# A change to a kernel

A Trainium2 kernel in raw Bass. Each change is traced through the code before it is run; then its result is given, and at the end why.

## The inputs

From the reference program:

~~~python
D_MODEL = 1024
BATCH = 1
SEQ = 1024
DEPTH = 2
DEC_BATCH = 8
DEC_SEQ = 4
PAST_LEN = 8192
PAGE_SIZE = 128
N_MIXERS = 2
BRANCH = D_MODEL
HEAD_DIM = 128
N_HEADS = BRANCH // HEAD_DIM
HEAD_DK = HEAD_DIM
HEAD_DV = HEAD_DIM
CONV_W = 3
HGRN_CHUNK = 64
N_CONV_LAYERS = (DEPTH + 1) // 2
N_HGRN_LAYERS = DEPTH // 2
RMS_EPS = 1e-6
LOG_F_FLOOR = -20.0
kernel_name = "hybrid_shortconv_hgrn2_decode_step"
_drawn_inputs = setup_inputs
def setup_inputs(seed: int = 0) -> dict:
    key = jax.random.key(seed)
    ks = jax.random.split(key, 11)
    E = BRANCH
    return {
        "x_prompt": jax.random.normal(ks[0], (BATCH, SEQ, D_MODEL), jnp.float32),
        "x_sample": jax.random.normal(ks[1], (DEC_BATCH, DEC_SEQ, D_MODEL), jnp.float32),
        "state_conv": jax.random.normal(ks[2], (N_CONV_LAYERS, DEC_BATCH, CONV_W - 1, E), jnp.float32),
        "state_hgrn": 0.5 * jax.random.normal(ks[3], (N_HGRN_LAYERS, DEC_BATCH, N_HEADS, HEAD_DK, HEAD_DV), jnp.float32),
        "norm_pre": 1.0 + 0.05 * jax.random.normal(ks[4], (DEPTH, D_MODEL), jnp.float32),
        "w_in": jax.random.normal(ks[5], (DEPTH, D_MODEL, 4 * E), jnp.float32) * D_MODEL ** -0.5,
        "conv_w": jax.random.normal(ks[6], (N_CONV_LAYERS, CONV_W, E), jnp.float32) * CONV_W ** -0.5,
        "hgrn_lb_logits": 0.5 * jax.random.normal(ks[7], (N_HGRN_LAYERS, E), jnp.float32),
        "hgrn_onorm": 1.0 + 0.05 * jax.random.normal(ks[8], (N_HGRN_LAYERS, HEAD_DV), jnp.float32),
        "w_out": jax.random.normal(ks[9], (DEPTH, E, D_MODEL), jnp.float32) * E ** -0.5,
        "norm_post": 1.0 + 0.05 * jax.random.normal(ks[10], (DEPTH, D_MODEL), jnp.float32),
    }
def setup_inputs(seed=0):
    import zlib
    import numpy as np
    out = dict(_drawn_inputs(seed))
    spreads = {}
    factors = {}
    for name, (base, spread) in spreads.items():
        noise = np.random.default_rng([zlib.crc32(name.encode()), seed]).standard_normal(out[name].shape)
        drawn = base * np.exp(spread * noise) if base else spread * noise
        out[name] = __import__('jax').numpy.asarray(drawn.astype(out[name].dtype))
    for name, factor in factors.items():
        out[name] = (out[name] * factor).astype(out[name].dtype)
    return out
~~~

## The kernel

This version passes the check below. Parts that the changes do not touch are left out, as marked.

~~~python
from contextlib import ExitStack
import concourse.bass as bass
from concourse import mybir
F32 = mybir.dt.float32
F32R = mybir.dt.float32r
U8 = mybir.dt.uint8
ALU = mybir.AluOpType
ACT = mybir.ActivationFunctionType
AX = mybir.AxisListType
P = 128
HP = P // 2
D = 1024
KT = D // P
NP = 1024
NB, NS = 8, 4
NSAMP = NB * NS
T = NP + NSAMP
CH = T // 3
# ... lines 19 to 27 left out
MASKED = (8, 16)
TT = CK + 1
# ... lines 30 to 32 left out
HT, QT = T // 2, T // 4
NQ = 4
KH = KT // 2
# ... lines 36 to 40 left out
class Events:
    def __init__(self, sem, names, last=None):
        self.sem, self.names = sem, list(names)
        self.index = {n: k for k, n in enumerate(self.names)}
        self.last = {n: k for k, n in enumerate(last)} if last else self.index
        self.cursor = 0
    def now(self, name):
        round_, k = divmod(self.cursor, len(self.names))
        index = self.last if round_ >= WRITTEN - 1 else self.index
        assert index[name] == k, (name, k)
        self.cursor += 1
        return self.sem
    def many(self, *names):
        for n in names:
            self.now(n)
        return self.sem, len(names)
    def at(self, round_, name):
        index = self.last if isinstance(round_, int) and round_ == KT - 1 else self.index
        return round_ * len(self.names) + index[name] + 1
def build(nc, x_prompt, x_sample, state_conv, state_hgrn, norm_pre, w_in, conv_w, lb_logits, onorm,
          w_out, norm_post, y_prompt, y_sample, conv_p, conv_s, hgrn_p, hgrn_s):
    ctx = ExitStack()
    with ctx:
        def sb(name, shape, dt=F32):
            return ctx.enter_context(nc.sbuf_tensor(name, shape, dt))
        def sem(name):
            return ctx.enter_context(nc.semaphore(name))
        REG = 2 * KT * T
        SLOT = 2 * KH * HT
        reg_a = sb("reg_a", [P, REG], F32R)
        reg_b_at = nc.sbuf_base
        reg_b = sb("reg_b", [P, REG], F32R)
        ARENA = 11800
        arena_at = nc.sbuf_base
        arena = sb("arena", [P, ARENA])
# ... lines 76 to 84 left out
        B_OP = {"m1": operand(reg_a, 0), "m2": operand(reg_a, 1), "m6": operand(reg_a, 2), "m7": operand(reg_a, 3),
                "m5": operand(reg_b, 0), "m4": operand(reg_b, 1), "m3": operand(reg_b, 2)}
        o_raw = nc.alloc_sbuf_tensor_at("o_raw", [P, KT * T], F32, offset=reg_b_at + 4 * 3 * SLOT)
        h_raw = o_raw[:, :].rearrange("p (k t) -> p k t", k=KT)
        def wout_tile(reg, m):
            if m < 2:
                return [wsplit[:, m, i].rearrange("p k c -> p (k c)") for i in range(2)]
            at = 2 * (m - 2) * D
            return [reg[:, at + i * D:at + (i + 1) * D] for i in range(2)]
        ident = sb("ident", [P, P])
        cst = sb("cst", [P, 65])
        PRE, POST, CW, LBL, ONRM = 0, 2 * KT, 4 * KT, 7 * KT, 8 * KT
# ... lines 97 to 101 left out
        bmask = sb("bmask", [P, NB])
        small = sb("small", [P, 48])
        class Plan:
            def __init__(self, at=0):
                self.at = at
            def take(self, n):
                self.at += n
                assert self.at <= ARENA, self.at
                return arena[:, self.at - n:self.at]
        pl = Plan(SLOT)
# ... lines 112 to 121 stand in the diff
        pl = Plan(WORK)
        UL = 2 + NP
        c_u = pl.take(UL + NB * (NS + 2))
        c_acc = pl.take(T)
        c_m1 = pl.take(HT)
        c_gate = pl.take(T)
        c_w = pl.take(3)
        c_s3 = pl.take(KH * P)
        RING = 3 * 2 * KH * P
        ring_at = ARENA - RING
        pl.take(ring_at - pl.at)
        ring = pl.take(RING)
        LAST_P = 2 * KT
        last_s, last_p = ring[:, 0:P], ring[0:LAST_P, P:2 * P]
        w_ring = nc.alloc_sbuf_tensor_at("w_ring", [P, RING], F32R, offset=arena_at + 4 * ring_at)
        def w_block(name):
            i = PRODUCTS.index(name)
            n = 2 * KH * P
# ... lines 140 to 143 left out
            v = v.rearrange("p (s k c) -> p s k c", s=2, k=KH)
            return [v[:, s] for s in range(2)]
        A11, A12, A21, A22 = wraw[:, 1, 0:KH], wraw[:, 1, KH:], wraw[:, 0, 0:KH], wraw[:, 0, KH:]
        S3 = c_s3.rearrange("p (k c) -> p k c", k=KH)
        A_RAW = {"m1": A11, "m2": A12, "m6": A11, "m7": S3, "m5": A21, "m4": A22, "m3": A12}
        pl = Plan()
# ... lines 150 to 174 left out
        def rows_at(at):
            return arena[:, at:at + D]
        o_x = [rows_at(i * D) for i in range(3)]
        o_n = [rows_at((3 + i) * D) for i in range(2)]
        o_t = rows_at(5 * D + 224 + T)
        o_g = rows_at(8 * T + 64)
        o_tr = [rows_at(8 * T + 64 + (1 + i) * D) for i in range(2)]
        assert 8 * T + 64 + 3 * D <= ARENA
        def raw_tile(ap):
            return ap.rearrange("p (k c) -> p k c", k=KT)
        out1_top = nc.alloc_sbuf_tensor_at("w_out1_raw", [P, 4 * D], F32, offset=reg_b_at + 4 * 3 * SLOT)
        OUT1_RAW = (wraw[:, 0], wraw[:, 1], *[raw_tile(out1_top[:, i * D:(i + 1) * D]) for i in range(4)],
                    raw_tile(rows_at(5 * D)), raw_tile(rows_at(5 * D + 224 + T + D)))
        TOP_A = 12 * D
        out2_top = nc.alloc_sbuf_tensor_at("w_out2_raw", [P, 4 * D + 2 * QD], F32, offset=reg_b_at - 4 * REG + 4 * TOP_A)
        OUT2_AGAIN = (*[raw_tile(out2_top[:, i * D:(i + 1) * D]) for i in range(4)], *[raw_tile(r) for r in o_tr],
                      wraw[:, 0], wraw[:, 1])
        smp_o = sb("smp_o", [P, KT * NSAMP])
        smp_x = (arena[:, 6 * D:6 * D + QD], out2_top[:, 4 * D:4 * D + QD])
        smp_g = (o_tr[1][:, 0:QD], out2_top[:, 4 * D + QD:])
        smp_h = o_tr[1][:, QD:2 * QD]
        smp_t, smp_n = r_tt[:, 0:QD], r_tt[:, QD:2 * QD]
        same_row = r_os
        def o_part(i, half):
            rows = (wraw[:, 0].rearrange("p k c -> p (k c)"), wraw[:, 1].rearrange("p k c -> p (k c)"), r_q, r_vr)[i]
# ... lines 200 to 207 stand in the diff
        proj_done = sem("proj_done")
        bank_free = [sem(f"bank_free{i}") for i in range(4)]
        pool_ev = Events(sem("pool_ev"), ["id0", "id"] + [f"m{m}{s}" for m in MASKED for s in "abc"]
# ... lines 211 to 220 stand in the diff
        eps_set = sem("eps_set")
        K_PE, K_DVE, K_ACT = sem("const_pe"), sem("const_dve"), sem("const_act")
        F_ACT = Events(sem("first_act"), [f"g{q}" for q in range(NQ)])
        F_DVE = Events(sem("first_dve"), ["st", "cw", "a0", "a1", "a2", "last", "o"])
        W_HI = Events(sem("block_hi"), PRODUCTS)
        W_LO = Events(sem("block_lo"), ["s3", "s1", "m1", "m2", "s2", "s4", "m6", "m7", "m5", "m4", "m3"])
        M_PE = Events(sem("block_product"), [f"{m}{q}" for m in PRODUCTS for q in range(2)])
        C_ACT = Events(sem("conv_act"), [f"{s}{side}{q}" for side in "ab" for s in ("m1", "u2", "m7") for q in range(2)]
                       + ["g1", "g0"])
        PAIR = [f"c{x}{{}}{q}" for x in ("11", "22", "21") for q in range(2)]
        C_DVE = Events(sem("conv_dve"), [n.format("a") for n in PAIR] + ["u0", "u10", "u11", "st", "cw", "a0", "a1", "a2", "last"]
                       + [n.format("b") for n in PAIR[0:2]] + ["acc0"] + [n.format("b") for n in PAIR[2:]])
        O_DVE = Events(sem("conv_out_dve"), ["acc10", "acc11", "oz", "o"])
# ... lines 234 to 236 left out
        A_PO = Events(sem("out_act"), ["s0", "s1", "sd1", "sq", "sd2"])
        V_PO = Events(sem("out_dve"), ["t0", "ms", "t1", "rs", "x1", "rs2", "xn"])
        P_TR = Events(sem("turn_pe"), ["ta", "tb"])
        V_TR = Events(sem("turn_dve"), ["ga", "gb", "lo"])
        A_TR = Events(sem("turn_act"), ["hi"])
        A_P2 = Events(sem("out2_act"), ["s0", "s1", "sd1"])
        V_P2 = Events(sem("out2_dve"), ["t0", "ms", "t1", "rs", "x"])
        first_half_x = sem("first_half_x")
        Q_PE = [Events(sem("sample_pe"), ["y", "n1", "n2", "tr"]), Events(sem("sample2_pe"), ["y", "n1"])]
        Q_ACT = [Events(sem("sample_act"), ["sq", "sd", "sq2", "sd2", "hi"]), Events(sem("sample2_act"), ["sq", "sd"])]
        Q_DVE = [Events(sem("sample_dve"), ["t", "rs", "x", "rs2", "xn", "g", "lo"]),
                 Events(sem("sample2_dve"), ["t", "rs", "x"])]
# ... lines 249 to 253 left out
        V_Y = Events(sem("out2_sum"), ["y0", "y1"])
        q_sig, z_sig = sem("q_sig"), sem("z_sig")
        PR = Events(sem("rec_pe"), ["vt", "kst", "dg", "L8", "os", "us", "L16", "L64", "L32", "kt", "u", "o0", "o1"],
# ... lines 257 to 259 left out
        VR = Events(sem("rec_dve"), GATED + ["u2", "w4", "u4", "qb", "k3c", "kl", "as", "w8", "u8", "w16", "u16", "am", "w32", "c8",
# ... lines 261 to 263 left out
        AR = Events(sem("rec_act"), ["gc", "vh", "vt", "sv", "kts", "qr", "kr", "os", "sqs", "q32", "k32", "kt", "sq0", "sq1", "sd"],
# ... lines 265 to 267 left out
        E_ACT = Events(sem("last_head_act"), ["fa", "k", "qc"])
# ... lines 269 to 291 left out
        OUT_RAW = (wraw[:, 0], wraw[:, 1], *[r[:, 0:D].rearrange("p (k c) -> p k c", k=KT) for r in (r_q, r_vr, r_f)],
                   wraw[:, 0], wraw[:, 1], r_q[:, 0:D].rearrange("p (k c) -> p k c", k=KT))
# ... lines 294 to 300 left out
        def store_sample(engine, q):
            cols, own = quarter(q)
            engine.dma_start(y_sample.rearrange("b s d -> (b s) d")[:, cols], smp_x[1][own, :]).then_inc(smp_out, 16)
        VALUE_BANK = 3
        FIRST = ((0, 0), (0, 1), (1, 0), (1, 1), (0, 2), (1, 2), (2, 0), (2, 1), (2, 2))
        block = ctx.enter_context(nc.Block())
        @block.sync
        def _(sp):
            def load_w(n, src, slot, half, guard=True):
                if guard:
                    sp.wait_ge(w_lo, n - 1)
                sp.dma_start(wraw[:, slot], src).then_inc(w_in_s[slot], 16)
# ... lines 313 to 333 stand in the diff
            def load_pair(n, side, first=False):
                p = 2 * n + side
                for slot, t in ((0, 1 + 2 * side), (1, 2 * side)):
                    src = wsrc(w_in[0], n * P + (P + COL0[t]))
                    if first:
                        sp.wait_ge(w_lo, 3 + slot)
                    else:
                        sp.wait_ge(W_LO.sem, W_LO.at(p - 1, ("m4", "m3")[slot]))
# ... lines 342 to 352 left out
            def load_x(i):
                if i >= 3:
                    sp.wait_ge(V_PO.sem, V_PO.at(i - 3, "xn"))
# ... lines 356 to 359 left out
            for k in range(KT):
                if k < 2:
                    sp.wait_ge(W_LO.sem, W_LO.at(LASTP, ("m4", "m3")[k]))
# ... lines 363 to 368 left out
            for q in range(4):
                cols, own = quarter(q)
                sp.dma_start(smp_x[0][own, :], sample_x_rows(x_sample)[:, cols]).then_inc(smp_x_in[0], 16)
                sp.dma_start(smp_g[0][own, :], norm_post[0:1, cols].broadcast_to([NSAMP, QD])).then_inc(smp_g_in[0], 16)
# ... lines 373 to 377 left out
            sp.dma_start(o_g, norm_post[0:1, :].broadcast_to([P, D])).then_inc(g_in, 16)
            QC, FC, VC, ZC = 0, D, 2 * D, 3 * D
            for i in range(CK):
                if i == 0:
# ... lines 382 to 387 left out
                    for q in range(4):
                        cols, own = quarter(q)
                        sp.dma_start(x1_dram[NP:T, cols], smp_x[0][own, :]).then_inc(smp_kept, 16)
# ... lines 391 to 418 left out
            for q in range(4):
                cols, own = quarter(q)
# ... lines 421 to 464 left out
        def _(pool):
            pool.memset(ident[:, :], 0.0).then_inc(pool_ev.now("id0"), 1)
            pool.wait_ge(pool_ev.sem, pool_ev.at(0, "id0"))
            pool.affine_select(out=ident[:, :], in_=ident[:, :], compare_op=ALU.not_equal, fill=1.0, base=0,
                               pattern=[[-1, P]], channel_multiplier=1).then_inc(pool_ev.now("id"), 1)
            for i, m in enumerate(MASKED):
# ... lines 471 to 473 left out
                pool.memset(scr, 1.0).then_inc(pool_ev.now(f"m{m}a"), 1)
                pool.wait_ge(pool_ev.sem, pool_ev.at(0, f"m{m}a"))
                pool.affine_select(out=v, in_=v, compare_op=ALU.is_ge, fill=0.0, base=0,
                                   pattern=[[-2 * m, nb], [0, m]], channel_multiplier=1).then_inc(pool_ev.now(f"m{m}b"), 1)
                pool.wait_ge(pool_ev.sem, pool_ev.at(0, f"m{m}b"))
                pool.affine_select(out=v, in_=v, compare_op=ALU.is_ge, fill=0.0, base=m - 1,
                                   pattern=[[2 * m, nb], [0, m]], channel_multiplier=-1).then_inc(pool_ev.now(f"m{m}c"), 1)
            for g in range(3):
                own = bmask[g * NSAMP:(g + 1) * NSAMP, :]
                pool.memset(own, 1.0).then_inc(pool_ev.now(f"b{g}a"), 1)
                pool.wait_ge(pool_ev.sem, pool_ev.at(0, f"b{g}a"))
                pool.affine_select(out=own, in_=own, compare_op=ALU.is_ge, fill=0.0, base=0,
                                   pattern=[[-NS, NB]], channel_multiplier=1).then_inc(pool_ev.now(f"b{g}b"), 1)
                pool.wait_ge(pool_ev.sem, pool_ev.at(0, f"b{g}b"))
                pool.affine_select(out=own, in_=own, compare_op=ALU.is_ge, fill=0.0, base=NS - 1,
                                   pattern=[[NS, NB]], channel_multiplier=-1).then_inc(pool_ev.now(f"b{g}c"), 1)
            pool.wait_ge(pool_ev.sem, pool_ev.at(0, "b2c"))
            for scr, n, blk, ev in ((st_m8, P, B8, "d"), (st_m4[0:NSAMP, :], NSAMP, B4, "e")):
                pool.memset(scr, 1.0).then_inc(pool_ev.now(ev + "0"), 1)
                pool.wait_ge(pool_ev.sem, pool_ev.at(0, ev + "0"))
                v = scr.rearrange("p (b r) -> p b r", r=blk)
                pool.affine_select(out=v, in_=v, compare_op=ALU.is_ge, fill=0.0, base=0,
                                   pattern=[[-blk, n // blk], [0, blk]], channel_multiplier=1).then_inc(pool_ev.now(ev + "1"), 1)
                pool.wait_ge(pool_ev.sem, pool_ev.at(0, ev + "1"))
                pool.affine_select(out=v, in_=v, compare_op=ALU.is_ge, fill=0.0, base=0,
                                   pattern=[[blk, n // blk], [1, blk]], channel_multiplier=-1).then_inc(pool_ev.now(ev + "2"), 1)
            pool.memset(r_qb[:, :], 0.0).then_inc(pool_ev.now("qb0"), 1)
            pool.memset(r_as[:, :], 0.0).then_inc(pool_ev.now("as0"), 1)
# ... lines 502 to 504 left out
                    pool.wait_ge(ot_done, h)
                ones = arena[:, 0:2 * T].rearrange("p (g b n) -> p g b n", g=2, n=B8)[:, :, :, B4 - 1]
                pool.memset(ones, 1.0).then_inc(pool_one, 1)
                pool.wait_ge(VR.sem, VR.at(h, "kq"))
                pool.memset(r_am, 0.0).then_inc(am_zero, 1)
            for h in range(KT):
                set_places(h)
# ... lines 512 to 527 stand in the diff
                pe.wait_ge(S_DN.sem, S_DN.at(i, "xn"))
                if i >= 2:
                    pe.wait_ge(S_DT.sem, S_DT.at(i - 2, "tb"))
# ... lines 531 to 538 stand in the diff
                for k in range(KT):
                    rhs = [s[:, k, c * CH:(c + 1) * CH] for s in src]
                    for i, (wi, hi) in enumerate(((0, 0), (1, 0), (0, 1))):
                        mm = nc.tensor.matmul(bank[b][:, 0:CH], w[wi][:, k, :], rhs[hi],
                                              start=(k == 0 and i == 0), stop=(k == KT - 1 and i == 2))
                mm.then_inc(proj_done, 1)
            def slot(i):
                return [wsplit[:, i, 0], wsplit[:, i, 1]]
            def first_group(g):
# ... lines 548 to 575 stand in the diff
                w = w_block(name)
                for q in range(2):
                    guards(q)
                    for k in range(KH):
                        for i, (wi, hi) in enumerate(((0, 0), (1, 0), (0, 1))):
                            mm = nc.tensor.matmul(bank[banks[q]][:, 0:QT], w[wi][:, k, :],
                                                  B_OP[name][hi][:, k, q * QT:(q + 1) * QT],
                                                  start=(start and k == 0 and i == 0),
                                                  stop=(k == KH - 1 and i == 2), skip_group_check=not start)
                    mm.then_inc(M_PE.now(f"{name}{q}"), 1)
            def pair_products(j, side, first=False):
# ... lines 587 to 589 left out
                def x_free(q):
# ... lines 591 to 595 left out
                    elif side == 0:
                        if q:
                            pe.wait_ge(bank_free[3], emptied(NQ))
                    else:
                        pe.wait_ge(bank_free[q], emptied(NQ))
                def y_free(q):
# ... lines 602 to 605 left out
                    else:
                        pe.wait_ge(bank_free[2], emptied(NQ))
# ... lines 608 to 616 left out
                block_product(p, "m6", X, False, lambda q: pe.wait_ge(C_ACT.sem, C_ACT.at(j - 1, f"m1{s}{q}")))
# ... lines 618 to 623 left out
                block_product(p, "m4", Z_BANKS, False, lambda q: pe.wait_ge(C_ACT.sem, C_ACT.at(j - 1, f"m7{s}{q}")))
                block_product(p, "m3", X, False, lambda q: pe.wait_ge(C_DVE.sem, C_DVE.at(j - 1, f"c22{s}{q}")))
# ... lines 626 to 632 left out
            nc.tensor.transpose(bank[6][:, 0:P], c_last[:, LAST_P:], ident[:, :]).then_inc(tail_pe, 1)
            nc.tensor.transpose(bank[7][0:LAST_P, 0:P], c_last[:, 0:LAST_P], ident[:, :]).then_inc(tail_pe, 1)
            o0 = planes(reg_a)
            def sample_products(layer, b, raws):
                for k in range(KT):
                    for q in range(4):
                        cols, own = quarter(q)
# ... lines 640 to 656 left out
            def turn_rows(i):
                r = rows_of(i)
                pe.wait_ge(V_PO.sem, V_PO.at(i, "xn"))
# ... lines 660 to 663 left out
                for half, name in enumerate(("ta", "tb")):
                    for k in range(4):
                        kk = half * 4 + k
# ... lines 667 to 700 left out
            pe.wait_ge(Q_DVE[0].sem, Q_DVE[0].at(0, "xn"))
# ... lines 702 to 719 left out
            def level(h, m, b, keys_of=r_K, queries_of=r_Q, packed=None):
                b = bank[b]
                if m >= 32:
                    for c in range(CK):
                        rows, cols = slice(c % 2 * HP, (c % 2 + 1) * HP), slice(c * HP, (c + 1) * HP)
# ... lines 725 to 728 left out
                        dst = cols if packed is None else slice(packed + c // 2 * HP, packed + (c // 2 + 1) * HP)
# ... lines 730 to 773 left out
            def rec(h, s, last, final=False):
# ... lines 775 to 828 left out
                elif s == 10:
                    pe.wait_ge(VR.sem, VR.at(h, f"s{CK - 1}"))
                    for c in range(CK):
                        dst = bank[3 + c // 4][:, tokens(c % 4)]
# ... lines 833 to 844 left out
                    pe.wait_ge(V_TR.sem, V_TR.at((2, 5, 7)[c], "lo"))
                    if c == NCH - 1:
                        pe.wait_ge(Q_DVE[0].sem, Q_DVE[0].at(0, "lo"))
# ... lines 848 to 937 left out
            for n, i in enumerate(ORDER2):
# ... lines 939 to 952 left out
                if n == 0:
                    pe.wait_ge(o_lo, KT)
                    pe.wait_ge(w_lo, NW3 + KT)
# ... lines 956 to 959 left out
            sample_norm(1, 2 * (SAMPLE2 % 4) + 1, 0, "n1", "sq")
        @block.scalar
        def _(act):
            A = nc.scalar.activation
            def split_hi(s, half, used, dst=None):
                act.wait_ge(w_in_s[s], (half + LOADED2) * 16)
                act.wait_ge(proj_done, used)
# ... lines 967 to 976 stand in the diff
                  scale=1.0 / D).then_inc(S_AN.now("sd"), 1)
            def first_hi(t):
                act.wait_ge(w_in_s[t % 2], 16 * (t // 2 + 1))
                if t >= 2:
# ... lines 981 to 991 stand in the diff
                b = (0, 2)[q % 2]
                a, e = q * QT, min((q + 1) * QT, NP)
                ins = A(c_u[:, 2 + a:2 + e], bank[b][:, 0:e - a], ACT.Copy)
                if q == NQ - 1:
                    ins = A(us[:, :, 2:], bank[b][:, e - a:QT].rearrange("p (b s) -> p b s", b=NB), ACT.Copy)
# ... lines 997 to 1018 stand in the diff
            def sums_hi(name, event, dst):
                act.wait_ge(T_DVE.sem, T_DVE.at(0, event))
                kk, tt = {"t1": (0, 0), "t3": (0, 1), "t2": (1, 1), "t4": (1, 0)}[event]
                if event == "t4":
                    act.wait_ge(proj_done, 4 * NQ)
                A(B_OP[dst][0], h_raw[:, kk * KH:(kk + 1) * KH, tt * HT:(tt + 1) * HT],
                  ACT.Copy).then_inc(T_ACT.now(name), 1)
            def block_hi(p, name, first=False):
                if name == "m1":
                    act.wait_ge(w_in_s[1], 16 * p + 48)
                elif name == "m4":
                    act.wait_ge(w_in_s[0], 16 * p + 48)
                elif name in ("m6", "m7", "m5", "m3"):
                    act.wait_ge(W_LO.sem, W_LO.at(p, {"m6": "s2", "m7": "s3", "m5": "s1", "m3": "s4"}[name]))
                if not first:
                    act.wait_ge(M_PE.sem, M_PE.at(p - 1, f"{name}1"))
                elif name in ("m1", "m2"):
                    act.wait_ge(proj_done, 3 * NQ)
                elif name in ("m6", "m7"):
                    act.wait_ge(proj_done, 4 * NQ)
                A(w_block(name)[0], A_RAW[name], ACT.Copy).then_inc(W_HI.now(name), 1)
            first_hi(2)
            sums_hi("h5", "t1", "m5")
            sums_hi("h7", "t3", "m7")
            first_hi(3)
# ... lines 1044 to 1046 left out
            for q in range(NQ):
                act.wait_ge(proj_done, 3 * NQ + q + 1)
                A(c_gate[:, q * QT:(q + 1) * QT], bank[J0_BANK[q]][:, 0:QT], ACT.Sigmoid).then_inc(F_ACT.now(f"g{q}"), 1)
            for name in PRODUCTS[2:]:
                block_hi(0, name, True)
            def move(j, what, s, banks, product, dst, guard):
                p = 2 * j - 2 + "ab".index(s)
                for q in range(2):
# ... lines 1055 to 1057 left out
                    A(dst[:, q * QT:(q + 1) * QT], bank[banks[q]][:, 0:QT], ACT.Copy).then_inc(C_ACT.now(f"{what}{s}{q}"), 1)
# ... lines 1059 to 1162 left out
                    act.wait_ge(P_TR.sem, P_TR.at(i - 2, "tb"))
# ... lines 1164 to 1172 left out
            def evac(kind, c, done, h, b=None):
                act.wait_ge(proj_done, done)
                src = bank[c if b is None else b][:, 0:CH]
                cols = slice(c * CH, (c + 1) * CH)
# ... lines 1177 to 1236 left out
            def move32(h):
                act.wait_ge(PR.sem, PR.at(h, "L32"))
                for odd in range(2):
                    for two in range(2):
                        at, first = odd * HP + two * 32, two * HP
                        dst = r_am[first:first + 32, :].rearrange("p (c two t) -> p c two t", two=2, t=P)
# ... lines 1243 to 1245 left out
            def move_wide(h):
                act.wait_ge(PR.sem, PR.at(h, "L32"))
                act.wait_ge(VR.sem, VR.at(h, "c16"))
                for odd in range(2):
                    for two in range(2):
                        at, first = odd * HP + two * 32, two * HP
                        dst = r_am[first:first + 32, :].rearrange("p (c two t) -> p c two t", two=2, t=P)
                        src = bank[4][at:at + 32, 0:256].rearrange("p (c t) -> p c t", t=HP)
                        A(dst[:, :, odd, first + 32:first + 64], src[:, :, two * 32:two * 32 + 32], ACT.Copy)
                for odd in range(2):
                    dst = r_am[0:HP, :].rearrange("p (c two t) -> p c two t", two=2, t=P)
# ... lines 1257 to 1278 left out
                        act.wait_ge(V_TR.sem, V_TR.at(CK - 1, "lo"))
# ... lines 1280 to 1337 left out
                    act.wait_ge(V_TR.sem, V_TR.at(CK - 1, "lo"))
# ... lines 1339 to 1358 left out
            def split_out(k):
                act.wait_ge(*OUT_LANDED[k])
                act.wait_ge(proj_done, G_OUT2 if k else G_OUT2 - 3)
                A(wout_tile(reg_a, k)[0].rearrange("p (k c) -> p k c", k=KT), OUT_RAW[k], ACT.Copy).then_inc(w_hi, 1)
            act.wait_ge(VR.sem, VR.at(KT - 1, "lb"))
            for c in range(NCH):
                act.wait_ge(bank_free[c], emptied(bank_use(NW2) + 3 + 4 * (KT - 1)))
# ... lines 1366 to 1368 left out
            A(r_Q, r_q, ACT.Copy).then_inc(E_ACT.now("qc"), 1)
# ... lines 1370 to 1385 left out
            act.wait_ge(w_lo, NW3 + KT)
# ... lines 1387 to 1416 left out
                store_sample(act, q)
        @block.vector
        def _(dve):
            V = nc.vector
            def split_lo(count, s, dst=None, hi=None):
                dve.wait_ge(w_hi, count)
                d, h = (wsplit[:, s, 1], wsplit[:, s, 0]) if dst is None else (dst, hi)
# ... lines 1424 to 1451 stand in the diff
                dve.wait_ge(proj_done, 2 * q + 2)
                dve.wait_ge(bank_free[2 * q % 4], emptied(2 * q // 4 + 1))
                b = J0_BANK[(2 * q + 1) % 4]
                a, e = q * QT, min((q + 1) * QT, NP)
                ins = V.tensor_tensor(c_u[:, 2 + a:2 + e], c_u[:, 2 + a:2 + e], bank[b][:, 0:e - a], ALU.mult)
                if q == NQ - 1:
                    ins = V.tensor_tensor(us[:, :, 2:], us[:, :, 2:], bank[b][:, e - a:QT].rearrange("p (b s) -> p b s", b=NB),
                                          ALU.mult)
                ins.then_inc(bank_free[(2 * q + 1) % 4], 1)
            def first_lo(t):
# ... lines 1462 to 1492 stand in the diff
                V.tensor_copy(masks[m][:, :], st_ms[:, 64 * i:64 * i + 64])
            V.tensor_copy(mask8[:, :], st_m8)
            V.tensor_copy(mask4[:, :], st_m4[0:NSAMP, :])
            V.memset(c_u[:, 0:2], 0.0)
            def taps(j, ev, round_):
                V.tensor_copy(us[:, :, 0:2], c_st[:, bass.ds(j * 2 * NB, 2 * NB)]
                              .rearrange("p (b w) -> p b w", b=NB)).then_inc(ev.now("st"), 1)
                for w in range(3):
                    ins = V.tensor_copy(c_w[:, w:w + 1], cst[:, bass.ds(j + CW + w * KT, 1)])
# ... lines 1502 to 1504 left out
                V.tensor_scalar(accs, us[:, :, 0:NS], c_w[:, 0:1], None, ALU.mult).then_inc(ev.now("a0"), 1)
                for w in (1, 2):
# ... lines 1507 to 1509 left out
                    V.scalar_tensor_tensor(accs, us[:, :, w:w + NS], c_w[:, w:w + 1], accs, ALU.mult,
                                           ALU.add).then_inc(ev.now(f"a{w}"), 1)
                V.tensor_copy(c_last[:, bass.ds(j * 2, 2)], c_u[:, NP:NP + 2])
                V.tensor_copy(c_last[:, bass.ds(j * 16 + LAST_P, 16)].rearrange("p (b w) -> p b w", b=NB),
                              us[:, :, NS:]).then_inc(ev.now("last"), 1)
            B11, B12 = h_raw[:, 0:KH, 0:HT], h_raw[:, 0:KH, HT:]
            B21, B22 = h_raw[:, KH:, 0:HT], h_raw[:, KH:, HT:]
            def sums_lo(name, hi_name, src, dst):
                dve.wait_ge(T_ACT.sem, T_ACT.at(0, hi_name))
                V.tensor_tensor(B_OP[dst][1], src, B_OP[dst][0].bitcast(F32), ALU.subtract).then_inc(T_DVE.now(name), 1)
            def block_sums(p, *names):
                for name in names:
# ... lines 1522 to 1528 left out
                    elif name == "s2":
                        dve.wait_ge(W_LO.sem, W_LO.at(p, "m2"))
# ... lines 1531 to 1535 left out
            def block_lo(p, *names):
                for name in names:
                    dve.wait_ge(W_HI.sem, W_HI.at(p, name))
                    hi, lo = w_block(name)
                    V.tensor_tensor(lo, A_RAW[name], hi.bitcast(F32), ALU.subtract).then_inc(W_LO.now(name), 1)
# ... lines 1541 to 1543 left out
            V.tensor_tensor(B11, B12, B11, ALU.subtract).then_inc(T_DVE.now("t1"), 1)
            dve.wait_ge(T_DVE.sem, T_DVE.at(0, "t1"))
            V.tensor_tensor(B12, B22, B12, ALU.subtract).then_inc(T_DVE.now("t3"), 1)
            for c in (1, 3):
                dve.wait_ge(bank_free[c], emptied(2))
# ... lines 1549 to 1551 left out
            for q in range(NQ):
                dve.wait_ge(proj_done, 2 * NQ + q + 1)
                cols = slice(q * QT, (q + 1) * QT)
                V.tensor_tensor(c_acc[:, cols], bank[J0_BANK[q]][:, 0:QT], c_acc[:, cols], ALU.mult).then_inc(bank_free[q], 1)
            dve.wait_ge(T_DVE.sem, T_DVE.at(0, "t3"))
            V.tensor_tensor(B22, B22, B11, ALU.subtract).then_inc(T_DVE.now("t2"), 1)
            def first_gate(q):
                dve.wait_ge(F_ACT.sem, F_ACT.at(0, f"g{q}"))
                cols = slice(q * QT, (q + 1) * QT)
# ... lines 1561 to 1579 left out
            def combine(j, what, s, moved, product, banks, dst, src):
                p = 2 * j - 2 + "ab".index(s)
                for q in range(2):
                    dve.wait_ge(C_ACT.sem, C_ACT.at(j - 1, f"{moved}{s}{q}"))
                    dve.wait_ge(M_PE.sem, M_PE.at(p, f"{product}{q}"))
                    cols = slice(q * QT, (q + 1) * QT)
                    V.tensor_tensor(dst[:, cols], src[:, cols], bank[banks[q]][:, 0:QT],
                                    ALU.add).then_inc(C_DVE.now(f"{what}{s}{q}"), 1)
            def conv_o_lo(k):
                dve.wait_ge(oc_hi, k + 1)
                hi, lo = planes(reg_a)
                V.tensor_tensor(lo[:, k, 0:NP], o_raw[:, k * T:k * T + NP], hi[:, k, 0:NP].bitcast(F32),
                                ALU.subtract).then_inc(oc_lo, 1)
            def out_lo(k):
                hi, lo = [w.rearrange("p (k c) -> p k c", k=KT) for w in wout_tile(reg_b, k)]
                dve.wait_ge(w_hi, NW1 + k + 1)
                V.tensor_tensor(lo, OUT1_RAW[k], hi.bitcast(F32), ALU.subtract).then_inc(w_lo, 1)
            def last_half(j):
                for q in range(2):
                    dve.wait_ge(M_PE.sem, M_PE.at(2 * j - 1, f"m3{q}"))
                    cols = slice(HT + q * QT, HT + (q + 1) * QT)
# ... lines 1601 to 1699 left out
                    V.tensor_scalar(smp_n, smp_x[0], small[:, 46:47], None, ALU.mult).then_inc(ev.now("xn"), 1)
# ... lines 1701 to 1708 left out
                    dve.wait_ge(Q_ACT[0].sem, Q_ACT[0].at(0, "hi"))
# ... lines 1710 to 1729 left out
            def turned(i):
                r = rows_of(i)
                dst = o_tr[i % 2].rearrange("p (k t) -> p k t", k=KT)
                if i >= 2:
                    dve.wait_ge(A_TR.sem, A_TR.at(i - 2, "hi"))
                    dve.wait_ge(V_TR.sem, V_TR.at(i - 2, "lo"))
# ... lines 1736 to 1744 left out
                dve.wait_ge(A_TR.sem, A_TR.at(i, "hi"))
# ... lines 1746 to 1780 left out
            def pairs(ap, m):
# ... lines 1782 to 1805 left out
            def masked(m, b):
                dst = r_am.rearrange("p (c b two r) -> p c b two r", c=CK, two=2, r=m)[:, :, :, 1, :]
# ... lines 1808 to 1897 left out
            def out2_lo(k):
                hi, lo = [w.rearrange("p (k c) -> p k c", k=KT) for w in wout_tile(reg_a, k)]
                dve.wait_ge(w_hi, NW3 + k + 1)
                V.tensor_tensor(lo, OUT_RAW[k], hi.bitcast(F32), ALU.subtract).then_inc(w_lo, 1)
            def rec(h, s, last, final=False):
# ... lines 1903 to 1975 left out
                elif s == 7 and final:
# ... lines 1977 to 1983 left out
                    dst = r_am[0:HP, :].rearrange("p (c two t) -> p c two t", two=2, t=P)[:, :, :, HP:]
# ... lines 1985 to 1992 left out
                elif s == 9:
                    dve.wait_ge(PR.sem, PR.at(h, "u"))
                    dve.wait_ge(s0_out, h * 16 + 16)
                    for c in range(CK):
                        cols = slice(c * P, (c + 1) * P)
# ... lines 1998 to 2020 left out
            def evac(kind, c, j):
                sig, buf = (q_sig, r_q) if kind == "q" else (z_sig, r_g)
                cols = slice(c * CH, (c + 1) * CH)
# ... lines 2024 to 2090 left out
~~~

## The check

Each version is built for the chip and then run in the instruction-level simulator with its race detector on. The run must end, and the outputs must be finite and agree with the reference within bounds. A version can fail by a data race, a semaphore race, a deadlock, NaN or inf, wrong values, a read of memory that it has not written, or a refusal by the build. The simulator fills memory that was never written with NaN and refuses most reads of bytes that still belong to an earlier tile.

## Change 1, to the kernel above

~~~diff
--- before.py
+++ after.py
@@ -112,10 +112,13 @@
         c_st = pl.take(KT * 2 * NB)
         c_last = pl.take(KT * 18)
         WORK = pl.at
+        pl.take(2 + NP + NB * (NS + 2))
         st_row = pl.take(D)
         st_vec = pl.take(P)
-        st_x = [pl.take(D) for _ in range(3)]
-        st_n = [pl.take(D) for _ in range(2)]
+        first_x = nc.alloc_sbuf_tensor_at("first_x", [P, KT * D], F32, offset=reg_b_at - 4 * REG + 4 * 2 * SLOT)
+        st_x = [*[first_x[:, i * D:(i + 1) * D] for i in range(KT)], pl.take(D)]
+        st_d = [pl.take(P) for _ in range(2)]
+        SCALED = 4
         st_lb = pl.take(4 * KT).rearrange("p (a k) -> p a k", a=4)
         st_ms = pl.take(len(MASKED) * 64)
         st_m8, st_m4 = pl.take(P), pl.take(NSAMP)
@@ -200,8 +203,8 @@
             return rows[:, half * HALF:(half + 1) * HALF]
         bank = [ctx.enter_context(nc.psum_tensor(f"bank{i}", [P, 512], F32)) for i in range(8)]
         x1_dram = nc.dram_tensor("x1_scratch", (T, D), F32, kind="Internal").ap()
-        x_in = [sem(f"x_in{i}") for i in range(3)]
-        vec_in, cst_in = sem("vec_in"), sem("cst_in")
+        x_in = [sem(f"x_in{i}") for i in range(TT)]
+        pre_in, vec_in, cst_in = sem("norm_pre_in"), sem("vec_in"), sem("cst_in")
         w_in_s = [sem(f"w_loaded{i}") for i in range(2)]
         w_hi, w_lo = sem("w_hi"), sem("w_lo")
         out_in_q, out_in_v, out_in_f = sem("w_out_in_q"), sem("w_out_in_v"), sem("w_out_in_f")
@@ -211,10 +214,10 @@
                          + [f"b{g}{s}" for g in range(3) for s in "abc"]
                          + ["d0", "d1", "d2", "e0", "e1", "e2", "qb0", "as0"])
         S_AN = Events(sem("start_act_norm"), ["sq", "sd"])
-        S_AT = Events(sem("start_act_split"), ["hi"])
+        S_AT = Events(sem("start_act_split"), ["hi0", "hi1"])
         S_DN = Events(sem("start_dve_norm"), ["rs", "xn"])
         S_DT = Events(sem("start_dve_split"), ["ta", "tb"])
-        S_LO = Events(sem("start_dve_lo"), ["lo"])
+        S_LO = Events(sem("start_dve_lo"), ["lo0", "lo1"])
         T_DVE = Events(sem("sums_dve"), ["t1", "t3", "t2", "l7", "l6", "l5", "t4", "l4"])
         T_ACT = Events(sem("sums_act"), ["h5", "h7", "h6", "h4"])
         S_PE = Events(sem("start_pe"), ["ta", "tb"])
@@ -313,21 +316,21 @@
             def load_input(i):
                 r = rows_of(i)
                 src = x_prompt[0, i * P:(i + 1) * P, :] if i < 8 else x_sample.rearrange("b s d -> (b s) d")
-                sp.dma_start(st_x[i % 3][0:r, :], src).then_inc(x_in[i % 3], 16)
-            load_input(0)
-            for src, row, n in ((norm_pre, PRE, 2), (norm_post, POST, 2), (conv_w[0], CW, 3), (lb_logits, LBL, 1)):
-                sp.dma_start(st_vec[row:row + n * KT, :], src.rearrange("l (k p) -> (l k) p", p=P)).then_inc(vec_in, 16)
-            sp.dma_start(st_vec[ONRM:ONRM + 1, :], onorm).then_inc(vec_in, 16)
-            sp.dma_start(st_row[0:2 * NB, :], state_conv[0].rearrange("b w c -> (b w) c")).then_inc(cst_in, 16)
-            for i in range(9):
-                if i >= 3:
-                    sp.wait_ge(S_DN.sem, S_DN.at(i - 3, "xn"))
-                if i:
-                    load_input(i)
-                if i == 3:
+                sp.dma_start(st_x[i][0:r, :], src).then_inc(x_in[i], 16)
+            def load_vector(src, row, n, done):
+                sp.dma_start(st_vec[row:row + n * KT, :], src.rearrange("l (k p) -> (l k) p", p=P)).then_inc(done, 16)
+            for i in range(TT):
+                load_input(i)
+                if i == 0:
+                    load_vector(norm_pre, PRE, 2, pre_in)
+                if i == 2:
                     load_w(0, wsrc(w_in[0], 0), 0, 0, False)
                 if i == 4:
                     load_w(1, wsrc(w_in[0], 2 * D), 1, 0, False)
+            for src, row, n in ((norm_post, POST, 2), (conv_w[0], CW, 3), (lb_logits, LBL, 1)):
+                load_vector(src, row, n, vec_in)
+            sp.dma_start(st_vec[ONRM:ONRM + 1, :], onorm).then_inc(vec_in, 16)
+            sp.dma_start(st_row[0:2 * NB, :], state_conv[0].rearrange("b w c -> (b w) c")).then_inc(cst_in, 16)
             COL0 = (0, 2 * D, D, 3 * D)
             for t in (2, 3):
                 load_w(t, wsrc(w_in[0], COL0[t]), t % 2, 1)
@@ -512,16 +515,17 @@
         @block.tensor
         def _(pe):
             pe.wait_ge(pool_ev.sem, pool_ev.at(0, "id"))
-            pe.wait_ge(vec_in, 5 * 16)
-            nc.tensor.transpose(bank[7][:, 0:65], st_vec[0:65, :], ident[0:65, 0:65]).then_inc(K_PE, 1)
-            pe.wait_ge(cst_in, 16)
-            for k in range(KT):
-                mm = nc.tensor.transpose(bank[6][:, k * 16:(k + 1) * 16], st_row[0:16, k * P:(k + 1) * P],
-                                         ident[0:16, 0:16])
-                if k < NQ:
-                    mm.then_inc(bank_free[k], 1)
-            mm.then_inc(K_PE, 1)
-            pe.wait_ge(K_DVE, 2)
+            pe.wait_ge(pre_in, 16)
+            nc.tensor.transpose(bank[7][:, 0:2 * KT], st_vec[0:2 * KT, :], ident[0:2 * KT, 0:2 * KT]).then_inc(K_PE, 1)
+            def turn_constants():
+                pe.wait_ge(vec_in, 4 * 16)
+                pe.wait_ge(cst_in, 16)
+                pe.wait_ge(S_DT.sem, S_DT.at(7, "tb"))
+                nc.tensor.transpose(bank[6][:, 0:65], st_vec[0:65, :], ident[0:65, 0:65])
+                for k in range(KT):
+                    mm = nc.tensor.transpose(bank[6][:, P + k * 16:P + (k + 1) * 16], st_row[0:16, k * P:(k + 1) * P],
+                                             ident[0:16, 0:16])
+                mm.then_inc(K_PE, 1)
             pairs = ((3, 4), (5, 6))
             def turn_input(i):
                 r = rows_of(i)
@@ -531,8 +535,13 @@
                 for half in range(2):
                     for k in range(4):
                         kk = half * 4 + k
-                        mm = nc.tensor.transpose(bank[pairs[i % 2][half]][:, k * P:k * P + r],
-                                                 st_n[i % 2][0:r, kk * P:(kk + 1) * P], ident[0:r, 0:r])
+                        dst, src = bank[pairs[i % 2][half]][:, k * P:k * P + r], st_x[i][0:r, kk * P:(kk + 1) * P]
+                        if i < SCALED:
+                            mm = nc.tensor.matmul(dst, src, st_d[i % 2][:, :], start=True, stop=True)
+                        else:
+                            mm = nc.tensor.transpose(dst, src, ident[0:r, 0:r])
+                        if i == 0 and k < 2:
+                            mm.then_inc(bank_free[2 * half + k], 1)
                     mm.then_inc(S_PE.now("ta" if half == 0 else "tb"), 1)
             def group(b, w, src, c, use):
                 pe.wait_ge(bank_free[c], emptied(use))
@@ -548,28 +557,31 @@
                 t, q = (g % 2, g // 2) if g < 2 * NQ else (g // NQ, g % NQ)
                 b = J0_BANK[g % 4]
                 pe.wait_ge(bank_free[g % 4], emptied(g // 4))
-                pe.wait_ge(w_lo, t + 1)
-                pe.wait_ge(S_LO.sem, S_LO.at(q, "lo"))
+                pe.wait_ge(w_hi, t + 1)
                 w = slot(t % 2)
                 cols = slice(q % 2 * QT, (q % 2 + 1) * QT)
-                for k in range(KT):
-                    src = B_OP[(("m1", "m4"), ("m2", "m3"))[k // KH][q // 2]]
-                    for i, (wi, hi) in enumerate(((0, 0), (1, 0), (0, 1))):
+                for i, (wi, hi) in enumerate(((0, 0), (1, 0), (0, 1))):
+                    for k in range(KT):
+                        if i == 0 and k % KH == 0:
+                            pe.wait_ge(S_AT.sem, S_AT.at(q, f"hi{k // KH}"))
+                        elif i == 1 and k == 0:
+                            pe.wait_ge(w_lo, t + 1)
+                        elif i == 2 and k % KH == 0:
+                            pe.wait_ge(S_LO.sem, S_LO.at(q, f"lo{k // KH}"))
+                        src = B_OP[(("m1", "m4"), ("m2", "m3"))[k // KH][q // 2]]
                         mm = nc.tensor.matmul(bank[b][:, 0:QT], w[wi][:, k, :], src[hi][:, k % KH, cols],
                                               start=(k == 0 and i == 0), stop=(k == KT - 1 and i == 2))
                 mm.then_inc(proj_done, 1)
-            def keep_busy(n):
-                for k in range(n):
-                    nc.tensor.transpose(bank[0][:, 0:P], ident[:, :], ident[:, :])
-            BETWEEN = {2: 12, 3: 8, 4: 8}
-            START = {4: 0, 5: 1, 6: 2, 7: 3, 8: 4}
+            START = {3: (0,), 4: (1,), 6: (2, 3), 7: (4,)}
             for i in range(TT):
                 turn_input(i)
-                if i in BETWEEN:
-                    keep_busy(BETWEEN[i])
-                if i in START:
-                    first_group(START[i])
+                for g in START.get(i, ()):
+                    if g == 3:
+                        pe.wait_ge(K_DVE, 1)
+                    first_group(g)
             for g in range(5, 4 * NQ):
+                if g == 6:
+                    turn_constants()
                 first_group(g)
             def block_product(p, name, banks, start, guards):
                 pe.wait_ge(W_LO.sem, W_LO.at(p, name))
@@ -967,10 +979,10 @@
                 A(wsplit[:, s, 0] if dst is None else dst, wraw[:, s], ACT.Copy).then_inc(w_hi, 1)
             def normalise(i):
                 r = P if i < 8 else NSAMP
-                act.wait_ge(x_in[i % 3], 16 * (i // 3 + 1))
+                act.wait_ge(x_in[i], 16)
                 if i:
                     act.wait_ge(S_AN.sem, S_AN.at(i - 1, "sq"))
-                A(reg_b[0:r, 0:D], st_x[i % 3][0:r, :], ACT.Square,
+                A(reg_b[0:r, 0:D], st_x[i][0:r, :], ACT.Square,
                   accum_out=small[0:r, i:i + 1]).then_inc(S_AN.now("sq"), 1)
                 act.wait_ge(S_AN.sem, S_AN.at(i, "sq"))
                 A(small[0:r, 16 + i:17 + i], small[0:r, i:i + 1], ACT.Sqrt, bias=eps[0:r, :],
@@ -981,11 +993,10 @@
                     act.wait_ge(proj_done, 2 * NQ - 1 + t % 2)
                 A(wsplit[:, t % 2, 0], wraw[:, t % 2], ACT.Copy).then_inc(w_hi, 1)
             def token_hi(q):
-                act.wait_ge(S_DT.sem, S_DT.at((2, 4, 6, 8)[q], "tb"))
                 for kk in range(2):
-                    ins = A(B_OP[(("m1", "m4"), ("m2", "m3"))[kk][q // 2]][0][:, :, q % 2 * QT:(q % 2 + 1) * QT],
-                            h_raw[:, kk * KH:(kk + 1) * KH, q * QT:(q + 1) * QT], ACT.Copy)
-                ins.then_inc(S_AT.now("hi"), 1)
+                    act.wait_ge(S_DT.sem, S_DT.at((2, 4, 6, 8)[q], ("ta", "tb")[kk]))
+                    A(B_OP[(("m1", "m4"), ("m2", "m3"))[kk][q // 2]][0][:, :, q % 2 * QT:(q % 2 + 1) * QT],
+                      h_raw[:, kk * KH:(kk + 1) * KH, q * QT:(q + 1) * QT], ACT.Copy).then_inc(S_AT.now(f"hi{kk}"), 1)
             us = c_u[:, UL:].rearrange("p (b s) -> p b s", b=NB)
             def first_v(q):
                 act.wait_ge(proj_done, 2 * q + 1)
@@ -997,22 +1008,23 @@
                 ins.then_inc(bank_free[b], 1)
             act.wait_ge(eps_set, 1)
             A(small[:, 47:48], eps[:, :], ACT.Sqrt)
-            normalise(0)
-            normalise(1)
-            for i in range(9):
-                if i + 2 < TT:
-                    normalise(i + 2)
-                if i == 1:
-                    first_hi(0)
-                if i == 3:
-                    first_hi(1)
-                if i in (2, 4, 6, 8):
-                    token_hi(i // 2 - 1)
-                if i == 6:
-                    first_v(0)
-                if i == 8:
-                    first_v(1)
-            act.wait_ge(K_DVE, 3)
+            for i in range(3):
+                normalise(i)
+            first_hi(0)
+            normalise(3)
+            normalise(4)
+            token_hi(0)
+            first_hi(1)
+            normalise(5)
+            normalise(6)
+            first_v(0)
+            token_hi(1)
+            normalise(7)
+            normalise(8)
+            token_hi(2)
+            first_v(1)
+            token_hi(3)
+            act.wait_ge(K_DVE, 4)
             A(st_lb[:, 1], st_lb[:, 0], ACT.Exp).then_inc(K_ACT, 1)
             first_v(2)
             first_v(3)
@@ -1424,28 +1436,33 @@
                 V.tensor_tensor(d, wraw[:, s], h.bitcast(F32), ALU.subtract).then_inc(w_lo, 1)
             V.memset(eps[:, :], EPS).then_inc(eps_set, 1)
             dve.wait_ge(K_PE, 1)
-            V.tensor_copy(cst[:, :], bank[7][:, 0:65]).then_inc(K_DVE, 1)
-            dve.wait_ge(K_PE, 2)
-            V.tensor_copy(c_st, bank[6][:, 0:KT * 16]).then_inc(K_DVE, 1)
-            dve.wait_ge(K_DVE, 2)
-            V.tensor_tensor(st_lb[:, 0], cst[:, LBL:LBL + KT], cst[:, LBL:LBL + KT], ALU.subtract).then_inc(K_DVE, 1)
+            V.tensor_copy(cst[:, 0:2 * KT], bank[7][:, 0:2 * KT]).then_inc(K_DVE, 1)
+            def constants():
+                dve.wait_ge(K_PE, 2)
+                V.tensor_copy(cst[:, 2 * KT:], bank[6][:, 2 * KT:65]).then_inc(K_DVE, 1)
+                V.tensor_copy(c_st, bank[6][:, P:P + KT * 16]).then_inc(K_DVE, 1)
+                dve.wait_ge(K_DVE, 2)
+                V.tensor_tensor(st_lb[:, 0], cst[:, LBL:LBL + KT], cst[:, LBL:LBL + KT], ALU.subtract).then_inc(K_DVE, 1)
             def normalise(i):
                 r = P if i < 8 else NSAMP
                 dve.wait_ge(S_AN.sem, S_AN.at(i, "sd"))
                 V.reciprocal(small[0:r, 32 + i:33 + i], small[0:r, 16 + i:17 + i]).then_inc(S_DN.now("rs"), 1)
                 dve.wait_ge(S_DN.sem, S_DN.at(i, "rs"))
-                if i >= 2:
-                    dve.wait_ge(S_PE.sem, S_PE.at(i - 2, "tb"))
-                V.tensor_scalar(st_n[i % 2][0:r, :], st_x[i % 3][0:r, :], small[0:r, 32 + i:33 + i], None,
-                                ALU.mult).then_inc(S_DN.now("xn"), 1)
+                if i < SCALED:
+                    if i >= 2:
+                        dve.wait_ge(S_PE.sem, S_PE.at(i - 2, "tb"))
+                    V.tensor_scalar(st_d[i % 2][:, :], ident[:, :], small[:, 32 + i:33 + i], None,
+                                    ALU.mult).then_inc(S_DN.now("xn"), 1)
+                else:
+                    V.tensor_scalar(st_x[i][0:r, :], st_x[i][0:r, :], small[0:r, 32 + i:33 + i], None,
+                                    ALU.mult).then_inc(S_DN.now("xn"), 1)
             def token_lo(q):
-                dve.wait_ge(S_AT.sem, S_AT.at(q, "hi"))
                 cols = slice(q % 2 * QT, (q % 2 + 1) * QT)
                 for kk in range(2):
+                    dve.wait_ge(S_AT.sem, S_AT.at(q, f"hi{kk}"))
                     op = B_OP[(("m1", "m4"), ("m2", "m3"))[kk][q // 2]]
-                    ins = V.tensor_tensor(op[1][:, :, cols], h_raw[:, kk * KH:(kk + 1) * KH, q * QT:(q + 1) * QT],
-                                          op[0][:, :, cols].bitcast(F32), ALU.subtract)
-                ins.then_inc(S_LO.now("lo"), 1)
+                    V.tensor_tensor(op[1][:, :, cols], h_raw[:, kk * KH:(kk + 1) * KH, q * QT:(q + 1) * QT],
+                                    op[0][:, :, cols].bitcast(F32), ALU.subtract).then_inc(S_LO.now(f"lo{kk}"), 1)
             us = c_u[:, UL:].rearrange("p (b s) -> p b s", b=NB)
             accs = c_acc[:, NP:].rearrange("p (b s) -> p b s", b=NB)
             def first_u(q):
@@ -1462,31 +1479,49 @@
                 dve.wait_ge(w_hi, t + 1)
                 V.tensor_tensor(wsplit[:, t % 2, 1], wraw[:, t % 2], wsplit[:, t % 2, 0].bitcast(F32),
                                 ALU.subtract).then_inc(w_lo, 1)
-            normalise(0)
-            for i in range(9):
+            def scale_turned(i):
                 r = P if i < 8 else NSAMP
-                if i < 8:
-                    normalise(i + 1)
                 for half, name in enumerate(("ta", "tb")):
                     dve.wait_ge(S_PE.sem, S_PE.at(i, name))
                     src = bank[((3, 4), (5, 6))[i % 2][half]][:, :].rearrange("p (k t) -> p k t", k=4)[:, :, 0:r]
                     g = cst[:, PRE + 4 * half:PRE + 4 * half + 4].unsqueeze(2).broadcast_to([P, 4, r])
                     V.tensor_tensor(h_raw[:, 4 * half:4 * half + 4, i * P:i * P + r], src, g, ALU.mult).then_inc(S_DT.now(name), 1)
-                if i in (2, 4):
-                    first_lo(i // 2 - 1)
-                if i in (3, 5, 7):
-                    token_lo(i // 2 - 1)
-                if i == 8:
-                    first_u(0)
+            dve.wait_ge(pool_ev.sem, pool_ev.at(0, "id"))
+            normalise(0)
+            normalise(1)
+            dve.wait_ge(K_DVE, 1)
+            scale_turned(0)
+            normalise(2)
+            scale_turned(1)
+            first_lo(0)
+            normalise(3)
+            scale_turned(2)
+            normalise(4)
+            token_lo(0)
+            first_lo(1)
+            normalise(5)
+            scale_turned(3)
+            scale_turned(4)
+            normalise(6)
+            token_lo(1)
+            scale_turned(5)
+            scale_turned(6)
+            normalise(7)
+            normalise(8)
+            first_u(0)
+            token_lo(2)
+            scale_turned(7)
+            scale_turned(8)
+            first_u(1)
             token_lo(3)
-            first_u(1)
+            constants()
             dve.wait_ge(K_ACT, 1)
             V.reciprocal(st_lb[:, 2], st_lb[:, 1]).then_inc(K_DVE, 1)
-            dve.wait_ge(K_DVE, 4)
+            dve.wait_ge(K_DVE, 5)
             V.tensor_tensor(st_lb[:, 3], st_lb[:, 1], st_lb[:, 2], ALU.mult).then_inc(K_DVE, 1)
-            dve.wait_ge(K_DVE, 5)
+            dve.wait_ge(K_DVE, 6)
             V.tensor_tensor(lb[:, 0], st_lb[:, 3], st_lb[:, 3], ALU.subtract).then_inc(K_DVE, 1)
-            dve.wait_ge(K_DVE, 6)
+            dve.wait_ge(K_DVE, 7)
             V.tensor_scalar(lb[:, 1], lb[:, 0], -1.0, 1.0, ALU.mult, ALU.add).then_inc(K_DVE, 1)
             dve.wait_ge(pool_ev.sem, pool_ev.at(0, "as0"))
             for i, m in enumerate(MASKED):
~~~

### Trace

1. Hunks in order.
- Plan: `pl.take(2 + NP + NB * (NS + 2))` is reserved first. `first_x` aliases reg_a for eight input tiles, a ninth tile sits in the arena, `st_d` replaces `st_n`, and SCALED = 4.
- Semaphores: nine `x_in`, a new `pre_in`; S_AT and S_LO get two names each.
- Sync: all nine inputs load unguarded; norm_pre comes early, the other vectors late.
- PE: a small transpose to bank 7. `turn_constants` goes into bank 6 between groups 5 and 6. Tiles 0 to 3 use matmul by `st_d`, and `bank_free` is seeded from tile 0. The group loops are swapped with new waits, and START changes.
- ACT: new order, with split waits in `token_hi`.
- DVE: partial cst copy, `constants()`, in-place scaling, new order, K_DVE counts moved by one.

2. Space. T = 1056, REG = 16896, SLOT = 4224. `first_x` covers reg_a elements 8448 to 16640, inside REG, which are the slots of m6 and m7. `token_hi` writes m1 and m2 (reg_a 0 to 8448) and m4 and m3 (reg_b slots 1, 2); Square scratch is `reg_b[0:r, 0:D]`. None touches `first_x`. The first later writer is `sums_hi("h7", "t3", "m7")`, which waits T_DVE t3. DVE reaches t3 after `scale_turned(8)`, which waited S_PE of tile 8, so PE has finished its reads.

3. Arena. WORK = 4224 + 128 + 144 = 4496. c_u is 4496..5570, now reserved. st_row 5570..6594, st_vec ..6722, st_x[8] ..7746, st_d ..8002, st_lb ..8034, st_ms ..8162, st_m8 ..8290, st_m4 ..8322. The later plan has c_acc 5570..6626, c_m1 ..7154, c_gate ..8210, c_w ..8213, c_s3 ..8725, ring from 8728. The end is lower than before (11088), so it fits.

4. Can a convolution buffer be written while its startup tenant lives? `first_v(0)` writes c_u early, and c_u has no tenant now. c_acc covers st_row, read by `turn_constants`; `constants()` waits K_PE 2 before DVE moves on. c_gate covers st_lb, st_ms and st_d: ACT writes it only after proj_done 13. Group 12 waits for DVE's release of group 8, issued after the mask copies.

5. c_w (8210) lies under st_m8, read by the `mask8` copy on DVE. The call of `taps(0, ...)` is in left-out lines. It needs the finished u, and the wait for `bank_free` of 1 and 3 comes after `dve.wait_ge(T_DVE.sem, T_DVE.at(0, "t1"))`. That wait covers all earlier DVE work if the call stands there.

6. Loads. x_in[i] is waited at 16 by ACT; DVE and PE inherit it through sd and xn. vec_in gets three loads plus onorm = 4 × 16, which is the PE wait. All 65 rows are filled: 16 + 16 + 24 + 8 + 1, with norm_pre covered by pre_in. Whether the left-out body of `load_x` uses x_in is not visible.

7. Constants. Bank 7 columns 0:16 go to cst 0:16; bank 6 columns 16:65 go to the other 49. The state sits at 128:256 of bank 6, within 512. Bank 6 was last used by tile 7 (pair (5, 6)), and PE waits `S_DT.at(7, "tb")`. Tile 8 uses banks 3 and 4. J0_BANK is left out, but even group 0 follows tile 3, which waited S_DT of tile 1, after K_DVE 1. Bank 7 is therefore read before any group.

8. K_DVE: 1 cst head, 2 cst tail, 3 c_st, 4 difference, 5 reciprocal, 6 product, 7 lb0, 8 lb1. ACT waits 4, DVE waits 1, 2, 5, 6, 7, and PE waits 1. Each wait names the producer just needed, and c_st is covered by 5.

9. Tile products. For i < 4, r = 128: lhsT is `st_x` [128, 128] and rhs is diag [128, 128], giving the scaled transpose in fp32. All elements of `st_d` are written from ident, after DVE waits pool "id". `st_d[i % 2]` is reused after S_PE(i-2, tb). The four products share a bank with start set each time; only bits are cleared, and nothing accumulates (Trainium skill, "PSUM — Partial Sum Buffer"). For i >= 4 the in-place scale follows ACT's Square, through sd, and has identical source and destination.

10. bank_free seeds: half 0 gives 0 and 1, half 1 gives 2 and 3, one each, and k = 3 carries S_PE alone. The count matches the removed one.

11. Group loop. Start is at i = 0, k = 0, the first matmul; stop is at i = 2, k = 7, the last. hi weights wait w_hi t+1, hi tokens S_AT(q, hi0/hi1), lo weights w_lo, lo tokens S_LO. First trip q = 0: kk 0 is m1, kk 1 is m2, the same table as in `token_hi`. `token_hi(q)` waits tiles 2, 4, 6, 8: tokens 264, 528, 792, 1056 need at most 384, 640, 896, 1056. The ta half holds k 0..3, matching kk 0. `token_lo` reads h_raw after S_AT, which follows S_DT.

12. Deadlock, start. DVE n0 n1 s0 n2 s1 lo0 n3 s2 n4 tl0 lo1 n5 s3 s4. ACT n0 n1 n2 hi0 n3 n4 th0 hi1 n5 n6 fv0 th1. tl0 needs th0, which needs s2: earlier. lo1 needs hi1, after th0. s4 needs tile 4, after group 0, which needs lo0 and tl0: both earlier.

13. Middle. tl1 needs th1, which needs fv0 (group 0) and s4: present. s5 needs tile 5, after group 1 (lo1, S_LO 0). s6 needs tile 6. n7 and n8 follow th1 on ACT. fu0 needs group 1 and fv0. tl2 needs th2, which needs s6. s7 needs tile 7, after groups 2 and 3 (tl1).

14. End. s8 needs tile 8, after group 4, which needs tl2 and bank 0 emptied by fv0. fu1 needs group 3 and fv1, which follows th2. tl3 needs th3, which needs s8. `constants()` needs group 5, which needs fu0 and tl2. Group 6 needs fv1 and tl3; group 7 needs fu1. ACT then gets K_DVE 4. No cycle.

15. Event order: DVE calls normalise and scale_turned each in index order 0..8, and the S_AT and S_LO names alternate as listed, so the assertion holds. The removed `keep_busy` carried no increment.

16. Weighing: no fault found. The riskiest access is `first_x` over the m6 and m7 slots, closed by DVE's S_PE wait for tile 8 before t3. What remains is left-out use of x_in, K_DVE or the renamed events. The forecast is a pass.

Verdict before the run: it passes the check (chance of passing: 84 in 100).

### Result

The version passed the check.

## Why change 1 passed

A near version failed with a data race:

~~~text
RaceCondition: Single-core race (core 0)
WRITE(arena) without proper synchronization with prior op WRITE(arena) that updates cst_in to 16, but this WRITE only waited on cst_in >= 0. The prior op is SDMA packets on HWDGE queue of SP (qSPDynamicHW) engines 0,1,2,3,4,5,6,7,8,9,10,11,12,13,14,15 (#16 on engine 0).
Prior Instruction I-75 :  SP DMACopy out=[dt.float32@arena_set+4496:[[11800, 16], [1, 1024]]] in=[dt.float32@in_state_conv_set:[[1024, 16], [1, 1024]]] queue=qSPDynamicHW mode=Copy oob_is_err=True cce_op=AluOpType.bypass single_packet=False ant_dge_precooked=True  update:S[cst_in]+=16
[cut]
~~~

From that version to this one:

~~~diff
--- before.py
+++ after.py
@@ -113,4 +113,5 @@
         c_last = pl.take(KT * 18)
         WORK = pl.at
+        pl.take(2 + NP + NB * (NS + 2))
         st_row = pl.take(D)
         st_vec = pl.take(P)
~~~

The riskiest place is the arena around `c_u`. WORK is 4224 + 128 + 144 = 4496, and `first_v(0)` writes `c_u` on ACT as soon as group 0 is done (`act.wait_ge(proj_done, 2 * q + 1)`).

The old kernel put `st_row` at the same 4496. It was protected because PE waited `pe.wait_ge(cst_in, 16)` before any group. The change moves that wait into `turn_constants`, called at `g == 6`, after groups 0 to 5. When `first_v(0)` runs, nothing it waited on orders it behind the state_conv DMA.

The added `pl.take(2 + NP + NB * (NS + 2))` reserves 1074 elements, so `st_row` becomes 5570..6594 and `c_u` has 4496..5570 to itself. The next tenant over `st_row` is `c_acc`. The printed DVE writes to it come after `constants()`, whose `dve.wait_ge(K_PE, 2)` carries the `cst_in` wait.

The near version lacks only this line. Its message names the DMA into `arena_set+4496`, 16 rows of 1024, and a later arena write that "only waited on cst_in >= 0". The second instruction is cut; it is likely the copy in `first_v(0)`. The rule, from the message, is that a write needs an ordering with the earlier DMA's completion. The Trainium skill, "DMA: Bandwidth & Descriptors", agrees that only the full semaphore count shows the data has landed.

The trace in hindsight. The forecast was right. Step 4 decided it: "c_u has no tenant now" is what the near version lacks, though step 16 ranked `first_x` as the riskiest access and never tied the reserved space to the late `cst_in` wait. Recounted: 4496 + 1074 = 5570, `c_acc` to 6626, ring from 8728. Step 4 left out that `c_m1` and `c_gate` also cover `st_x[8]`; step 5 left out that `c_s3` (8213..8725) lies over the end of `st_m8` and all of `st_m4` (8290..8322). Step 5 rested on the left-out call of `taps`, step 6 on the body of `load_x`, step 7 on J0_BANK. The pass settles these doubts for the simulator; a chip was not run.

To carry over. When a wait on a load is moved later so that work can start sooner, list every early writer whose buffer shares bytes with the load's destination, and check that each is still ordered behind the load or has its own space.
